# A change to a kernel

A Trainium2 kernel in raw Bass. Each change is traced through the code before it is run; then its result is given, and at the end why.

## The inputs

From the reference program:

~~~python
D_MODEL = 1024
BATCH = 1
SEQ = 256
DEPTH = 2
DEC_BATCH = 8
DEC_SEQ = 8
PAST_LEN = 2048
PAGE_SIZE = 128
POOL_GROUPS = 4
POOL_GROUP_DIM = 128
POOL_WIDTH = POOL_GROUPS * POOL_GROUP_DIM
POOL_WINDOWS = (2, 4, 8, 16)
POOL_BUF = max(POOL_WINDOWS) - 1
POOL_OUT_GROUP = D_MODEL // POOL_GROUPS
CONV_WIDTH = 512
CONV_KERNEL = 31
CONV_BUF = CONV_KERNEL - 1
DN_HEADS = 4
DN_DK = 128
DN_DV = 128
DN_QK = DN_HEADS * DN_DK
DN_V = DN_HEADS * DN_DV
QKV_WIDTH = 2 * DN_QK + DN_V
SHORT_KERNEL = 4
SHORT_BUF = SHORT_KERNEL - 1
CHUNK = 64
N_BRANCH = 3
POOL_OFF = 0
CONV_A_OFF = POOL_OFF + POOL_WIDTH
CONV_B_OFF = CONV_A_OFF + CONV_WIDTH
QKV_OFF = CONV_B_OFF + CONV_WIDTH
Z_OFF = QKV_OFF + QKV_WIDTH
DNA_OFF = Z_OFF + DN_V
DNB_OFF = DNA_OFF + DN_HEADS
GATE_OFF = DNB_OFF + DN_HEADS
IN_COLS = GATE_OFF + N_BRANCH * D_MODEL
D_FF = 2816
N_EXPERTS = 8
TOP_K = 2
D_FF_EXPERT = 1408
N_DENSE = (DEPTH + 1) // 2
N_MOE = DEPTH // 2
DEEPNORM_ALPHA = (2 * DEPTH) ** 0.25
~~~

The reference program's inputs, by name, type and shape:

~~~text
x_prompt: float32 [1, 256, 1024]
x_sample: float32 [8, 8, 1024]
state_pool: float32 [2, 8, 15, 512]
state_conv: float32 [2, 8, 30, 512]
state_qkv_conv: float32 [2, 8, 3, 1536]
state_delta: float32 [2, 8, 4, 128, 128]
w_in: float32 [2, 1024, 6664]
w_pool: float32 [2, 4, 128, 256]
pool_scale: float32 [2, 1024]
w_dw: float32 [2, 31, 512]
b_dw: float32 [2, 512]
conv_ln_g: float32 [2, 512]
conv_ln_b: float32 [2, 512]
w_conv_out: float32 [2, 512, 1024]
w_short: float32 [2, 4, 1536]
a_log: float32 [2, 4]
dt_bias: float32 [2, 4]
dn_norm_g: float32 [2, 128]
w_dn_out: float32 [2, 512, 1024]
w_out: float32 [2, 1024, 1024]
ln1_g: float32 [2, 1024]
ln1_b: float32 [2, 1024]
ffn_wg: float32 [1, 1024, 2816]
ffn_wu: float32 [1, 1024, 2816]
ffn_wd: float32 [1, 2816, 1024]
w_router: float32 [1, 1024, 8]
b_router: float32 [1, 8]
moe_wg: float32 [1, 8, 1024, 1408]
moe_wu: float32 [1, 8, 1024, 1408]
moe_wd: float32 [1, 8, 1408, 1024]
ln2_g: float32 [2, 1024]
ln2_b: float32 [2, 1024]
~~~

## The kernel

This version passes the check below. Parts that the changes do not touch are left out, as marked.

~~~python
import numpy as np
DEPTH, D, SEQ, NSEQ, TS = 2, 1024, 256, 8, 8
T = SEQ + NSEQ * TS
KT = D // 128
H = 4
CK, SK_, PB = 31, 4, 15
CB, SB = CK - 1, SK_ - 1
FT = 11
NE = 8
CAP = 128
ALPHA = (2 * DEPTH) ** 0.25
CHUNK = 64
# ... lines 13 to 50 left out
def build(nc, io):
# ... lines 52 to 57 left out
    with ctx:
# ... lines 59 to 86 left out
        (G, EXT) = lay(TOP, ("G", [128, 24, T], f32))
# ... lines 88 to 90 left out
        (qxp, qxs, qh, qT, kT, vT, Z, S, oT, tp, ts, TEMP) = lay(
            max(E1, E2), ("qxp", [128, 2, SB + SEQ], f32), ("qxs", [128, 2, NSEQ, SB + TS], f32),
            ("qh", [128, 12, NSEQ, SB], f32),
            ("qT", [128, H, T], f32), ("kT", [128, H, T], f32), ("vT", [128, H, T], f32), ("Z", [128, H, T], f32),
            ("S", [128, H, 128], f32), ("oT", [128, H, T], f32),
            ("tp", [128, 12, SB], f32), ("ts", [128, 12, NSEQ, SB], f32))
        (NT, YY, vb, kb, eg, aT, decT, dif, cacc, XX, T1, NN, kd, yb, E3) = lay(
            TEMP, *[(n, [128, H, 128], f32) for n in ("NT", "YY", "vb", "kb", "eg", "aT", "decT")],
# ... lines 99 to 101 left out
        gb, dec, uu, wT, vn, tt = XX, YY, XX, T1, NN, yb
# ... lines 103 to 166 left out
        dmm, d_act, d_dve = sem("dmm"), sem("d_act"), sem("d_dve")
        gb_made, dif_made, kdec_made, eg_made = sem("gb_made"), sem("dif_made"), sem("kdec_made"), sem("eg_made")
        arg_made, dec_made, x0_made, y0_made = sem("arg_made"), sem("dec_made"), sem("x0_made"), sem("y0_made")
        s_zero, rms_sq, rms_sum, rms_inv, o_made = sem("s_zero"), sem("rms_sq"), sem("rms_sum"), sem("rms_inv"), sem("o_made")
        vblk_made = sem("vblk_made")
        fraw_in = [sem(f"fraw_in{i}") for i in range(5)]
        f_hi, f_lo, f_done = sem("f_hi"), sem("f_lo"), sem("f_done")
        f_silu, f_uev, f_dev, f_h = sem("f_silu"), sem("f_uev"), sem("f_dev"), sem("f_h")
        f_hhi, f_hlo, acc_init = sem("f_hhi"), sem("f_hlo"), sem("acc_init")
        rt_done, rt_top, rt_exp, gx_made, gb_done, gb_copied = (
            sem("rt_done"), sem("rt_top"), sem("rt_exp"), sem("gx_made"), sem("gb_done"), sem("gb_copied"))
        xsum, asum, fsum, acc_summed = sem("xsum"), sem("asum"), sem("fsum"), sem("acc_summed")
        ab_made, ab_moved, rt_made, rt_moved = sem("ab_made"), sem("ab_moved"), sem("rt_made"), sem("rt_moved")
        pos_done, flag_made, gate_made = sem("pos_done"), sem("flag_made"), sem("gate_made")
        xt_mm, xt_act, xt_dve = sem("xt_mm"), sem("xt_act"), sem("xt_dve")
        m_raw = [sem(f"m_raw{i}") for i in range(MRAW)]
        m_hi, m_lo, m_done, m_up = sem("m_hi"), sem("m_lo"), sem("m_done"), sem("m_up")
        m_p, m_pt, m_ptc, m_gs, m_gsc, m_row = sem("m_p"), sem("m_pt"), sem("m_ptc"), sem("m_gs"), sem("m_gsc"), sem("m_row")
        tok_zero, tok_sum, tok_out = sem("tok_zero"), sem("tok_sum"), sem("tok_out")
        xg_in = [sem(f"xg_in{j}") for j in range(2)]
        m_g, m_xea, m_xev = sem("m_g"), sem("m_xea"), sem("m_xev")
        m_silu, m_h, m_t, m_thi, m_tlo = sem("m_silu"), sem("m_h"), sem("m_t"), sem("m_thi"), sem("m_tlo")
        m_yhi, m_ylo, m_sc, m_acc = sem("m_yhi"), sem("m_ylo"), sem("m_sc"), sem("m_acc")
        acc_ready = sem("acc_ready")
        block = ctx.enter_context(nc.Block())
        def rows(t):
            return 128 if t < 2 else 64
        def cols(t):
            return slice(128 * t, 128 * t + rows(t))
        def groups_of(u):
            return ["act"] if u < U_YP else ["act"] * 8 if u < U_YC else ["dve"] * 2 if u < U_WO else ["dve"]
        GROUPS = [k for u in range(NU) for k in groups_of(u)]
        FIRST = [sum(len(groups_of(v)) for v in range(u)) for u in range(NU)]
        def evicted(l, g):
            k = GROUPS[g]
            return (evict_act if k == "act" else evict_dve), l * GROUPS.count(k) + GROUPS[:g + 1].count(k)
        def bank_free(eng, l, g):
            n = l * len(GROUPS) + g - 4
            if n >= 0:
                eng.wait_ge(*evicted(*divmod(n, len(GROUPS))))
        def gbank(l, g):
# ... lines 208 to 228 stand in the diff
        PROD = [(t, n, e) for t in range(3) for n, e in products(t)]
        KINDS = [e for _, _, e in PROD]
        def number(l, t, name):
            return l * len(PROD) + [(a, b) for a, b, _ in PROD].index((t, name))
        def consumed(j):
            l, i = divmod(j, len(PROD))
            return (d_act if KINDS[i] == "act" else d_dve), l * KINDS.count(KINDS[i]) + KINDS[:i + 1].count(KINDS[i])
        def read(l, t, name):
            return consumed(number(l, t, name))
        def dbank(j):
            return PS[4 + j % 4]
        SPL, NSPL = {"d": 0, "c": 4, "o": 8, "m": 12, "x1": 20, "x2": 28}, 36
        def split(l, name, i):
            return 8 + l * NSPL + SPL[name] + i + 1
        def x_split(l):
            return 8 if l == 0 else split(l - 1, "x2", 7)
        LNT = [4, 8, 8]
        def ln_at(l, w):
            return l * sum(LNT) + sum(LNT[:w])
        def shifts(l, w):
            return 16 * l + 8 * (w - 1)
        def router_next(l, w):
            return (l, w) == (DEPTH - 1, 1)
        def sqs_at(l, w):
            return ln_at(l, w) - l - (w > 0)
        def conved(l, i):
            return tap_added, tap_at(l, i, CK - 1)
        def tap_at(l, i, k):
            return (4 * l + i) * CK + k + 1
        def e_range(l):
            return (0, 2) if l == 0 else (2, 2 + NE)
        def mwidth(i):
            return FUNIT if i < MG + MU else D
        def m_rest(n):
            return m_lo, n + 1
        def m_loaded(n):
            return m_raw[n % MRAW], (n // MRAW + 1) * 16
        XA0, XV0 = 6, 2
        def overflow(eng):
            eng.wait_ge(flag_made, 1)
            return eng.value_load(flag[0:1, 0:1], min_val=0, max_val=1) > 0
        STEPS = []
        def whole(u):
            return [("part", (u, p)) for p in range(4)] + [("unit", u)]
        for u in range(N_QKV):
            quarters = whole(u)
            STEPS += quarters[:2] + ([("ssq", u - 3)] if 3 <= u < 11 else []) + quarters[2:3]
            STEPS += ([("ab", 1)] if u == 5 else []) + quarters[3:]
            STEPS += ([("qact", u - 1)] if u else []) + [("qconv", u)]
            STEPS += [("ab", 0)] if u == 3 else []
            STEPS += [("root", 0)] if u == 10 else []
        fill = []
        for u in range(U_AB, U_YD - 2):
            if u == U_YP:
                fill += [("dsplit", 0), ("gap", 0), ("gap", 0)]
            if u == U_YC:
                fill += [("csplit", 0), ("gap", 0)]
            fill += whole(u)
            if U_AB <= u < U_POOL and (u - U_AB) % 2:
                fill += [("glu", (u - U_AB) // 2)]
        STEPS += [("qact", 11)] + fill[:8]
        fill = fill[8:]
        def pool_ops(i, part):
            return WINDOWS[i].bit_length() + (2 if part == 0 else 0)
        pools = [("pool", (i, part, s)) for i in range(4) for part in (1, 0) for s in range(pool_ops(i, part))]
        ptaps = [("ptap", (i, k)) for i in range(4) for k in range(CK)]
        LATE = 1.14
        WEIGHT = {"t": 1.93, "x": 0.08, "y": 1.51, "u": 0.88, "w": 0.72, "p": 0.42,
                  "k": 1.18, "v": 1.42, "A": 0.07, "n": 0.38, "s": 1.08}
        def weight(t, n):
            return WEIGHT.get(n[0], 1.0) * (LATE if t == 2 else 1.0)
        def ready(s):
# ... lines 301 to 306 stand in the diff
        queues = [(fill, len(fill), 0.0, total), (pools, len(pools), 14.0, early), (ptaps, len(ptaps), 5, early)]
        for t, n in CHAIN:
            STEPS += [("delta", (t, n))]
# ... lines 310 to 316 stand in the diff
        assert STEPS.index(("pool", (3, 0, 5))) < STEPS.index(("dsplit", 0))
        STEPS += [("delta", (2, "rs"))] + whole(U_YD - 2)
        for i in range(H):
            STEPS += [("delta", (2, f"b{i}")), ("rms", i)] + ([("osplit", i - 1)] if i else [])
        STEPS += [("osplit", H - 1)] + whole(U_YD - 1)
        for i in range(4):
            STEPS += whole(U_YD + i) + ([("mix", 2 * i - 2), ("mix", 2 * i - 1)] if i else [])
        STEPS += [("mix", 6), ("mix", 7)]
        for i in range(8):
            STEPS += ([("vblk", i // 2)] if i % 2 == 0 else []) + whole(U_WO + i) + [("delta", (2, f"s{i // 2}{i % 2}"))]
        STEPS += [("ln", 1)]
        @block.sync
        def _(sp):
            def load_block(l, b):
                n = l * NB + b
                if n >= 3:
                    m, c = divmod(n - 3, NB)
                    sp.wait_ge(w_lo, m * NU + min(2 * c + 2, NU))
                w = min(2, NU - 2 * b)
                sp.dma_start(raw[:, n % 3, 0:w, :], io["w_mix"][l, :, 2 * b:2 * b + w, :]).then_inc(raw_in[n % 3], 16)
            def load_experts(l):
                lo, hi = e_range(l)
                with sp.Fori(lo, hi) as e:
                    for i in range(FU):
                        sp.wait_ge(f_lo, e * FU + (i + 1))
                        k = KT if i < 2 * FT else FT
                        if l == 0:
                            o = i * UNIT if i < 2 * FT else 2 * FT * UNIT + (i - 2 * FT) * FUNIT
                            src = io["w_ffn"][bass.ds(e, 1), :, o:o + k * 128].rearrange("e p n -> p (e n)")
                            dst = fraw[:, i % 5, 0:k * 128]
                        else:
                            w = io["w_moe"][bass.ds(e - lo, 1)].rearrange("e p n -> p (e n)")
                            if i < 2 * FT:
                                o, n, c = (i % 2) * MG * FUNIT, FUNIT, i // 2
                            else:
                                o, n, c = (MG + MU) * FUNIT, D, i - 2 * FT
                            src = w[:, o:o + k * n].rearrange("p (k n) -> p k n", n=n)[:, :, 128 * c:128 * c + 128]
                            dst = fraw[:, i % 5, 0:k * 128].rearrange("p (k n) -> p k n", n=128)
                        sp.dma_start(dst, src).then_inc(fraw_in[i % 5], 16)
            sp.dma_start(X[:, 0:4, :], io["x"][:, 0:4, :]).then_inc(xa_in, 16)
            for l in range(DEPTH):
# ... lines 358 to 386 left out
                sp.wait_ge(*read(l, 1, "s1"))
                sp.dma_start(io["o_delta_p"][l], S[:, :, :]).then_inc(out_done, 16)
                for h in range(H):
                    sp.wait_ge(*read(l, 2, f"s{h}1"))
# ... lines 391 to 411 left out
        def _(pool):
# ... lines 413 to 427 left out
            def tap(l, i, k):
# ... lines 429 to 433 left out
                pool.tensor_tensor(cacc[:, i, :], cacc[:, i, :], G[:, 20 + n % 4, :], ALU.add).then_inc(tap_added, 1)
# ... lines 435 to 485 left out
        def _(act):
# ... lines 487 to 500 left out
            def unit(l, u):
# ... lines 502 to 521 left out
                elif u < U_POOL:
                    i = (u - U_AB) // 2
                    if (u - U_AB) % 2 == 0:
                        act.activation(cxp[:, i, CB:], pr, ACT.Copy, scale=0.5)
                        act.activation(cxs[:, i, :, CB:], sa, ACT.Copy, scale=0.5).then_inc(evict_act, 1)
                    else:
                        if i:
                            act.wait_ge(glu_done, l * 4 + i)
                        act.activation(std[:, :], bank[:, 0:T], ACT.Tanh, scale=0.5).then_inc(evict_act, 1)
# ... lines 531 to 533 left out
                elif u < U_G:
# ... lines 535 to 538 left out
                    act.activation(sq[:, i % 2, :], bank[:, 0:T], ACT.Tanh, scale=0.5).then_inc(evict_act, 1)
                else:
                    act.activation(G[:, u - U_G, :], bank[:, 0:T], ACT.Tanh, scale=0.5).then_inc(evict_act, 1)
            def part(l, u, p):
# ... lines 543 to 548 left out
                for m in (2 * p, 2 * p + 1):
# ... lines 550 to 553 left out
                    act.activation(yb[:, m % 2, :], gbank(l, g)[:, 0:T], ACT.Copy, scale=P(l, "pscale", m))\
                        .then_inc(evict_act, 1)
            def tap(l, i, k):
# ... lines 557 to 562 left out
                dst = cacc[:, i, :] if k == 0 else G[:, 20 + n % 4, :]
                kw = {"bias": P(l, "b_dw", i)} if k == 0 else {}
                f = ACT.Identity if k == 0 else ACT.Copy
                act.activation(dst[:, 0:SEQ], cxp[:, i, k:k + SEQ], f, scale=w, **kw)
                ins = act.activation(dst[:, SEQ:T].rearrange("p (b t) -> p b t", b=NSEQ), cxs[:, i, :, k:k + TS], f,
                                     scale=w, **kw)
# ... lines 569 to 574 left out
            def qact(l, i):
# ... lines 576 to 579 left out
                act.activation(yb[:, i % 2, :], dst, ACT.Tanh, scale=0.5).then_inc(qt_done, 1)
# ... lines 581 to 588 left out
            def ab_part(l, stage):
# ... lines 590 to 599 left out
                link(act.activation(tmp3[:, 1, :, :], tmp3[:, 1, :, :], ACT.Exp, scale=-1.0))
                act.activation(tmp3[:, 1, :, :], tmp3[:, 1, :, :], ACT.Ln, bias=1.0).then_inc(ab_act, 1)
                act.activation(tmp3[:, 2, 0, :], par[:, l, PAR["a_log"][0]:PAR["a_log"][0] + 4], ACT.Exp).then_inc(ab_act, 1)
                act.activation(sc[:, 1, :, :], ab[:, :, 4:8], ACT.Tanh, scale=0.5).then_inc(ab_act, 1)
            def ln(l, w):
# ... lines 605 to 614 left out
                act.activation(std[:, :], PS[7][:, 0:T], ACT.Sqrt, scale=1.0 / (128 * k),
# ... lines 616 to 618 left out
                        act.wait_ge(ln_norm, n0 + m + 1)
                        act.activation(X[:, m, :], X[:, m, :], ACT.Identity, bias=P(l, "ln2_b", m)).then_inc(aff_done, 1)
                    return
                if w == 1 and l == 0:
                    fhead(0, 0)
                    fhead(0, 1)
                elif w == 1:
                    mhead(0)
                    mhead(1)
                    return
                for m in range(k):
                    act.wait_ge(ln_norm, n0 + m + 1)
                    act.activation(Xh[:, m, :], X[:, m, :], ACT.Identity, bias=P(l, ("ln1_b", "ln2_b")[w - 1], m))\
                        .then_inc(split_hi, 1)
            def cnorm(l, stage):
                if stage == 1:
                    for m in range(4):
                        act.wait_ge(ln_norm, ln_at(l, 0) + m + 1)
                        act.activation(cacc[:, m, :], cacc[:, m, :], ACT.Identity, scale=P(l, "cg", m), bias=P(l, "cb", m))\
                            .then_inc(caff_done, 1)
                if stage == 2:
                    for m in range(4):
                        act.wait_ge(caff_done, l * 4 + m + 1)
                        if m < 2:
                            act.activation(sq[:, m, :], cacc[:, m, :], ACT.Tanh, scale=0.5).then_inc(csig, 1)
                if stage == 3:
                    for m in (2, 3):
                        act.wait_ge(csilu, l * 4 + m - 1)
                        act.activation(sq[:, m % 2, :], cacc[:, m, :], ACT.Tanh, scale=0.5).then_inc(csig, 1)
            def dsplit(l):
                act.wait_ge(unit_done, l * NU + U_YP)
                for i in range(4):
                    act.wait_ge(d_made, l * 8 + 2 * i + 2)
                    act.activation(Xh[:, 4 + i, :], dif[:, i, :], ACT.Copy).then_inc(split_hi, 1)
            def csplit(l):
                for m in range(4):
                    act.wait_ge(csilu, l * 4 + m + 1)
                    act.activation(Xh[:, m, :], cacc[:, m, :], ACT.Copy, scale=0.5).then_inc(split_hi, 1)
            def delta(l, t, name):
# ... lines 658 to 664 stand in the diff
                    act.wait_ge(z_done, 4 * (l + 1))
                    for m in range(4):
                        act.wait_ge(ln_cent, ln_at(l, 0) + m + 1)
                        if m >= 2:
                            act.wait_ge(ln_sqs, sqs_at(l, 0) + m - 1)
                        act.activation(sq[:, m % 2, :], cacc[:, m, :], ACT.Square).then_inc(ln_sq, 1)
                elif name == "cv":
                    act.activation(std[:, :], b[:, 0:T], ACT.Sqrt, scale=1.0 / 512, bias=1e-5).then_inc(inc, 1)
                elif name == "rs":
                    act.activation(std[0:8, :], b[0:8, 0:T], ACT.Sqrt, scale=1.0 / 128, bias=1e-6).then_inc(inc, 1)
                elif name == "gc":
                    act.activation(sc[0:r, 3:5, t, :], b[0:r, 0:8].rearrange("p (a h) -> p a h", a=2), ACT.Copy)
                    act.activation(sc[0:r, 5, t, :], b[0:r, 0:4], ACT.Exp)
                    if t:
                        act.wait_ge(*read(l, t - 1, "s1"))
                    act.activation(gs[:, :, :], b[:, 16:48].rearrange("p (h n) -> p h n", h=H), ACT.Exp).then_inc(inc, 1)
# ... lines 681 to 690 stand in the diff
                    if t < 2:
                        act.activation(uu[:, :, :], b4, ACT.Copy).then_inc(inc, 1)
                    else:
                        act.activation(uu[:, :, 0:r], b4, ACT.Copy).then_inc(inc, 1)
                elif name == "w":
                    act.activation(wT[:, :, 0:r], b4, ACT.Copy).then_inc(inc, 1)
                elif name == "v":
                    act.activation(vn[0:r, :, :], b[0:r, :].rearrange("p (h n) -> p h n", h=H), ACT.Copy).then_inc(inc, 1)
                elif name in ("o0", "o1"):
                    c0 = 128 * t + (64 if name == "o1" else 0)
                    act.activation(oT[:, :, c0:c0 + 64], b[:, 0:256].rearrange("p (h n) -> p h n", h=H), ACT.Copy)\
                        .then_inc(inc, 1)
                elif name == "o":
                    act.wait_ge(*read(l, 2, "o"))
                    act.wait_ge(*read(l, 1, "o1"))
                    act.wait_ge(csilu, 4 * (l + 1))
                    for h in range(H):
                        if h >= 2:
                            act.wait_ge(rms_sum, l * 2 + h - 1)
                        act.activation(sq[:, h % 2, :], oT[:, h, :], ACT.Square).then_inc(rms_sq, 1)
            def rms(l, h):
                act.wait_ge(o_made, l * 4 + h + 1)
                act.activation(Xh[:, 4 + h, :], oT[:, h, :], ACT.Copy).then_inc(split_hi, 1)
            def mix(l, m):
                act.wait_ge(mix_done, l * 8 + m + 1)
                act.activation(Mh[:, m, :], G[:, m, :], ACT.Copy).then_inc(split_hi, 1)
            def fhead(e, i):
                w = UNIT if i < 2 * FT else FUNIT
                act.wait_ge(fraw_in[i % 5], e * (FU // 5 * 16) + (i // 5 + 1) * 16)
                act.wait_ge(f_done, e * FU + (i + 1))
                act.activation(fh[:, i % 3, 0:w], fraw[:, i % 5, 0:w], ACT.Copy).then_inc(f_hi, 1)
            def ffn(l):
                lo, hi = e_range(l)
                def hhead(e, j):
                    if l == 0:
                        act.wait_ge(f_uev, e * FT + (2 + j + 1))
                    else:
                        act.wait_ge(f_h, (e - lo) * FT + (j + 1))
                    act.activation(Hh[:, j, :], hf[:, j % 2, :], ACT.Copy).then_inc(f_hhi, 1)
# ... lines 730 to 766 left out
            def experts():
# ... lines 768 to 774 left out
                act.activation(rk[:, 2], rk[:, 2], ACT.Exp).then_inc(rt_exp, 1)
# ... lines 776 to 785 left out
                def y_head(e):
# ... lines 787 to 789 left out
                    for c in range(2):
                        act.activation(yh[e % 2][:, 512 * c:512 * c + 512], PS[6 + c][:, :], ACT.Copy, scale=gslot[:, e:e + 1])\
# ... lines 792 to 869 left out
        def _(pe):
# ... lines 871 to 937 left out
            def ln(l, w):
                k, n0 = 8, ln_at(l, w)
                if w == 1:
                    pe.wait_ge(*read(l, 2, "s31"))
# ... lines 942 to 950 left out
            def delta(l, t, name):
                j, r = number(l, t, name), rows(t)
                if j % len(PROD) >= 4:
# ... lines 954 to 961 left out
                if name == "cm":
# ... lines 963 to 965 left out
                elif name == "cv":
# ... lines 967 to 983 left out
                elif name == "gc":
# ... lines 985 to 990 left out
                elif name == "R":
                    for h in heads:
                        ins = pe.matmul(out4(h, 128, r), gb[0:r, h, :], cum, start=True, stop=True)
                elif name in ("kt", "vt"):
                    if name == "kt":
                        pe.wait_ge(*read(l, 0, "n7"))
                        pe.wait_ge(qs_done, (l + 1) * 12)
                    src = kT if name == "kt" else vT
                    for h in heads:
                        ins = pe.transpose(out4(h, r, 128), src[:, h, cs], C("ident"))
                elif name == "G":
                    for h in heads:
                        ins = pe.matmul(out4(h, r, r), kT[:, h, cs], kT[:, h, cs], start=True, stop=True)
                elif name == "A":
                    pe.wait_ge(*read(l, 0, "n3"))
                    for h in heads:
                        ins = pe.matmul(out4(h, r, r), kT[:, h, cs], qT[:, h, cs], start=True, stop=True)
                elif name == "NT":
                    pe.wait_ge(*read(l, t, "G"))
                    for h in heads:
                        ins = pe.transpose(out4(h, r, r), NN[0:r, h, 0:r], C("ident", r)[:, 0:r])
                elif name[0] == "t" :
                    s = int(name[1])
                    if s == 1:
                        pe.wait_ge(x0_made, l * 3 + t + 1)
                        pe.wait_ge(*read(l, t, "NT"))
                    else:
                        pe.wait_ge(*read(l, t, f"x{s - 1}"))
                    for h in heads:
                        ins = pe.matmul(out4(h, r, r), NT[0:r, h, 0:r], XX[0:r, h, 0:r], start=True, stop=True)
                elif name[0] in "xy":
                    if name[1] == "1":
                        pe.wait_ge(y0_made, l * 3 + t + 1)
                    pe.wait_ge(*read(l, t, "t" + name[1]))
                    for h in heads:
                        a, c = (YY, T1) if name[0] == "x" else (T1, YY)
                        ins = pe.matmul(out4(h, r, r), a[0:r, h, 0:r], c[0:r, h, 0:r], start=True, stop=True)
                elif name == "u":
                    pe.wait_ge(*read(l, t, "y5" if t < 2 else "y2"))
                    for h in heads:
                        if t < 2:
                            ins = pe.matmul(out4(h, r, 128), YY[0:r, h, 0:r], vb[0:r, h, :], start=True, stop=True)
                        else:
                            ins = pe.matmul(out4(h, 128, r), vb[0:r, h, :], YY[0:r, h, 0:r], start=True, stop=True)
                elif name == "w":
                    for h in heads:
                        ins = pe.matmul(out4(h, 128, r), kb[0:r, h, :], YY[0:r, h, 0:r], start=True, stop=True)
                elif name in ("p0", "p1"):
                    c = int(name[1])
                    pe.wait_ge(*read(l, t, "w"))
                    if (t, c) == (0, 0):
                        pe.wait_ge(s_zero, l + 1)
                    else:
                        pe.wait_ge(*(read(l, t, "s0") if c else read(l, t - 1, "s1")))
                    for h in heads:
                        ins = pe.matmul(out4(h, 128, 128), wT[:, h, :], S[:, h, :], start=True, stop=True)
                elif name in ("o0", "o1"):
                    c = int(name[1])
                    q = slice(64 * c, 64 * c + 64)
                    for h in heads:
                        pe.matmul(out4(h, 128, 64), S[:, h, :], eg[:, h, q], start=(h == 0), stop=False, skip_group_check=True)
                    pe.wait_ge(*read(l, t, f"p{c}"))
                    for h in heads:
                        ins = pe.matmul(out4(h, 128, 64), vn[q, h, :], aT[q, h, q], start=False, stop=(h == H - 1),
                                        skip_group_check=True)
                elif name in ("s0", "s1"):
                    q = slice(64 * int(name[1]), 64 * int(name[1]) + 64)
                    for h in heads:
                        ins = pe.matmul(out4(h, 128, 128), kd[q, h, :], vn[q, h, :], start=True, stop=True)
                elif name == "p":
                    pe.wait_ge(*read(l, t, "w"))
                    pe.wait_ge(ss_in, 16 * (l + 1))
                    pe.wait_ge(*read(l, t, "A"))
                    for h in heads:
                        for i in range(NSEQ):
                            ins = pe.matmul(b[:, 16 * (8 * h + i):16 * (8 * h + i) + 16], Ss[:, h, i, :],
                                            wT[:, h, :].rearrange("p (a i n) -> p a i n", a=2, i=NSEQ)[:, :, i, :],
                                            start=True, stop=True)
                elif name == "v":
                    pe.wait_ge(*read(l, t, "p"))
                    for h in heads:
                        ins = pe.transpose(out4(h, r, 128), uu[:, h, 0:r], C("ident"))
                elif name == "o":
                    pe.wait_ge(*read(l, t, "v"))
                    for h in heads:
                        ins = pe.matmul(out4(h, 128, 64), vn[0:64, h, :], aT[0:64, h, 0:64], start=True, stop=True)
                else:
                    h, half = int(name[1]), int(name[2])
                    if half == 0:
                        pe.wait_ge(vblk_made, l * 4 + h + 1)
                    ins = pe.matmul(b[:, :], kd[0:64, h, :], vblk[:, 4 * half:4 * half + 4, :], start=True, stop=True)
                ins.then_inc(dmm, 1)
            def router(l):
                eight(wrt, PS[6], shifts(l, 2) - KT, rt_made)
                for q in range(6):
                    t, half = divmod(q, 2)
                    for k in range(4):
                        ins = pe.transpose(PS[q][0:rows(t), 128 * k:128 * k + 128], X[:, 4 * half + k, cols(t)], C("ident"))
                    ins.then_inc(xt_mm, 1)
                    if q == 1:
                        router_tokens()
# ... lines 1092 to 1292 left out
        def _(dve):
# ... lines 1294 to 1433 left out
            def cnorm(l, stage):
                n0 = ln_at(l, 0)
                if stage == 0:
                    dve.wait_ge(*read(l, 2, "cv"))
# ... lines 1438 to 1457 left out
            def decays_along(l, t):
                r = rows(t)
                dve.wait_ge(ab_dve, 2 * l + 2)
                if t:
                    dve.wait_ge(*read(l, t - 1, "p1"))
                dve.tensor_copy(gb[0:r, :, :], along(sc[0:r, 0, t, :], 128)).then_inc(gb_made, 1)
            def delta(l, t, name):
                j, r = number(l, t, name), rows(t)
                b = dbank(j)
                n4 = {"kt": 128, "vt": 128, "p0": 128, "p1": 128, "s0": 128, "s1": 128}.get(name, r)
                b4 = b[:, 0:4 * n4].rearrange("p (h n) -> p h n", h=H)
                p = "s" if t == 2 else "p"
                inc = consumed(j)[0]
                if dict(products(t))[name] == "dve" and name != "A":
                    dve.wait_ge(dmm, j + 1)
                def scal(i):
                    return sc[0:r, i, t, :]
                def lev(s, n="lev"):
                    o = CON[n][0] + 128 * s
                    return over(con[0:r, o:o + r], H)
                if name[0] == "n":
                    i = int(name[1])
                    dst = (qT if i < 4 else kT)[:, i % 4, :]
                    dve.wait_ge(qs_done, l * 12 + i + 1)
                    dve.scalar_tensor_tensor(out=dst, in0=dst, scalar=128 ** -0.5 if i < 4 else 1.0, in1=b[:, 0:T],
                                             op0=ALU.mult, op1=ALU.mult).then_inc(inc, 1)
                elif name == "rs":
                    dve.wait_ge(*read(l, t, "rs"))
                    dve.reciprocal(rstd[0:8, :], std[0:8, :]).then_inc(rms_inv, 1)
                elif name[0] == "b":
                    h = int(name[1])
                    dve.wait_ge(*read(l, 2, "o"))
                    dve.scalar_tensor_tensor(out=oT[:, h, :], in0=oT[:, h, :], scalar=P(l, "dn_g"), in1=b[:, 0:T],
                                             op0=ALU.mult, op1=ALU.mult).then_inc(inc, 1)
                elif name == "cm":
                    for m in range(4):
                        dve.wait_ge(*conved(l, m))
                        ins = dve.scalar_tensor_tensor(out=cacc[:, m, :], in0=b[:, 0:T], scalar=-1.0 / 512,
                                                       in1=cacc[:, m, :], op0=ALU.mult, op1=ALU.add)
                        if m < 3:
                            ins.then_inc(ln_cent, 1)
                    link(ins)
# ... lines 1500 to 1514 stand in the diff
                    dve.tensor_tensor(kb[0:r, :, :], b4[0:r], along(scal(6), 128), ALU.mult)
                    dve.tensor_tensor(kd[0:r, :, :], b4[0:r], along(scal(7), 128), ALU.mult).then_inc(inc, 1)
                elif name == "vt":
                    dve.tensor_tensor(vb[0:r, :, :], b4[0:r], along(scal(2), 128), ALU.mult).then_inc(inc, 1)
                    dve.wait_ge(dec_made, l * 3 + t + 1)
                    link(dve.scalar_tensor_tensor(out=dec[0:r, :, 0:r], in0=dec[0:r, :, 0:r], scalar=-1.0,
                                                  in1=over(C("strict_" + p, r), H), op0=ALU.mult, op1=ALU.mult))
                    link(dve.tensor_tensor(dec[0:r, :, 0:r], dec[0:r, :, 0:r], along(scal(1), r), ALU.mult))
                elif name == "G":
                    dve.tensor_tensor(NN[0:r, :, 0:r], b4[0:r], dec[0:r, :, 0:r], ALU.mult).then_inc(inc, 1)
                    dve.wait_ge(*read(l, t, "G"))
                    link(dve.tensor_tensor(XX[0:r, :, 0:r], NN[0:r, :, 0:r], lev(0), ALU.mult))
# ... lines 1527 to 1532 stand in the diff
                    dve.tensor_tensor(dst, qT[:, :, cols(t)], eg[:, :, 0:r], ALU.mult)
                    dve.wait_ge(dmm, j + 1)
                    dve.tensor_tensor(aT[0:r, :, 0:r], b4[0:r], decT[0:r, :, 0:r], ALU.mult).then_inc(inc, 1)
                elif name == "NT":
                    dve.wait_ge(*read(l, t, "NT"))
                    link(dve.tensor_tensor(YY[0:r, :, 0:r], NT[0:r, :, 0:r], lev(0, "lev0t"), ALU.mult))
                    dve.tensor_tensor(YY[0:r, :, 0:r], YY[0:r, :, 0:r], over(C("ident", r)[:, 0:r], H), ALU.add)\
                        .then_inc(y0_made, 1)
                elif name[0] == "t":
                    dve.tensor_tensor(T1[0:r, :, 0:r], b4[0:r], lev(int(name[1])), ALU.mult).then_inc(inc, 1)
                elif name[0] in "xy":
                    m = XX if name[0] == "x" else YY
                    s = int(name[1])
                    if s == 1:
                        dve.wait_ge(x0_made if name[0] == "x" else y0_made, l * 3 + t + 1)
                    elif name[0] == "y":
                        dve.wait_ge(*read(l, t, f"y{s - 1}"))
                    dve.tensor_tensor(m[0:r, :, 0:r], m[0:r, :, 0:r], b4[0:r], ALU.add).then_inc(inc, 1)
                elif name in ("p0", "p1"):
                    q = slice(64 * int(name[1]), 64 * int(name[1]) + 64)
                    dve.wait_ge(*read(l, t, "u"))
                    dve.tensor_tensor(vn[q, :, :], uu[q, :, :], b4[q], ALU.subtract).then_inc(inc, 1)
                elif name == "o1":
                    decays_along(l, t + 1)
                elif name in ("s0", "s1"):
                    c = int(name[1])
                    for h in range(H):
                        ins = dve.scalar_tensor_tensor(out=S[:, h, :], in0=S[:, h, :], scalar=gs[:, h, c:c + 1],
                                                       in1=b4[:, h, :], op0=ALU.mult, op1=ALU.add)
                    ins.then_inc(inc, 1)
                    dve.wait_ge(*read(l, t, name))
                elif name == "p":
                    dve.wait_ge(*read(l, t, "u"))
                    both = b[:, :].rearrange("p (h i a n) -> p h i a n", h=H, i=NSEQ, a=2)
                    at = [a.rearrange("p h (i n) -> p h i n", i=NSEQ) for a in (uu[:, :, 0:r], oT[:, :, cols(t)])]
                    dve.tensor_copy(at[1], both[:, :, :, 1, :])
                    dve.tensor_tensor(at[0], at[0], both[:, :, :, 0, :], ALU.subtract).then_inc(inc, 1)
                elif name == "o":
                    dve.wait_ge(*read(l, t, "p"))
                    dve.tensor_tensor(oT[:, :, cols(t)], oT[:, :, cols(t)], b4, ALU.add).then_inc(inc, 1)
                elif name == "v":
                    dve.wait_ge(*read(l, t, "v"))
                elif name[0] == "s":
                    h, half = int(name[1]), int(name[2])
                    q = slice(4 * half, 4 * half + 4)
                    dve.tensor_tensor(Ss[:, h, q, :], Ss[:, h, q, :], b[:, :].rearrange("p (n d) -> p n d", n=4), ALU.add)\
                        .then_inc(inc, 1)
            def vblk_of(l, h):
                dve.wait_ge(dmm, number(l, 2, f"s{h}0"))
# ... lines 1582 to 1584 left out
            def rms(l, h):
                dve.wait_ge(*read(l, 2, f"b{h}"))
# ... lines 1587 to 1600 left out
            def part(l, u, p):
# ... lines 1602 to 1605 left out
                for m in (2 * p, 2 * p + 1):
                    dve.wait_ge(*evicted(l, FIRST[U_YP] + m))
                    dve.scalar_tensor_tensor(out=G[:, m, :], in0=G[:, m, :], scalar=1.0, in1=yb[:, m % 2, :],
                                             op0=ALU.add, op1=ALU.mult).then_inc(yp_done, 1)
            def branch(l, u, gate0, last_branch):
# ... lines 1611 to 1613 left out
                for i in range(2):
                    g = FIRST[u] + i
                    m = 2 * (u - (U_YD if last_branch else U_YC)) + i
                    dve.scalar_tensor_tensor(out=tt[:, i, :], in0=G[:, gate0 + m, :], scalar=1.0, in1=gbank(l, g)[:, 0:T],
                                             op0=ALU.add, op1=ALU.mult).then_inc(evict_dve, 1)
                    dve.wait_ge(*evicted(l, g))
                    ins = dve.tensor_tensor(G[:, m, :], G[:, m, :], tt[:, i, :], ALU.add)
# ... lines 1621 to 1624 left out
            def mix(l, m):
                dve.wait_ge(split_hi, split(l, "m", m))
                dve.tensor_tensor(Ml[:, m, :], G[:, m, :], Mh[:, m, :].bitcast(f32), ALU.subtract).then_inc(split_lo, 1)
# ... lines 1628 to 1770 left out
                            if c < 2:
                                dve.wait_ge(m_up, 2 * e + c + 1)
                            else:
                                dve.wait_ge(m_done, e * MN + MG + MU)
                            w = min(512, FUNIT - 512 * c)
                            s = slice(512 * c, 512 * c + w)
                            dve.tensor_tensor(sg1[:, s], sg1[:, s], PS[3 + c][:, 0:w], ALU.mult).then_inc(m_h, 1)
                        for c in range(3):
                            if c == 1:
                                mlo(n + 3)
                            k = min(4, FT - 4 * c)
                            dve.wait_ge(m_thi, e * 3 + (c + 1))
                            dve.tensor_tensor(hTl[:, 4 * c:4 * c + k, :],
                                              PS[3 + c][:, 0:128 * k].rearrange("p (k n) -> p k n", k=k),
                                              hTh[:, 4 * c:4 * c + k, :].bitcast(f32), ALU.subtract).then_inc(m_tlo, 1)
                        if e < NE - 2:
                            turned(e, 0)
                            turned(e, 1)
                y_rest(NE - 1)
                for m in range(8):
                    add(NE // 2 - 1, m)
                dve.wait_ge(m_acc, 4 * NE)
            for m in range(KT):
                dve.wait_ge(split_hi, m + 1)
                dve.tensor_tensor(Xl[:, m, :], X[:, m, :], Xh[:, m, :].bitcast(f32), ALU.subtract).then_inc(split_lo, 1)
                if m % 4 == 3:
                    wrest(m // 4)
            dve.wait_ge(par_in, 16)
            for l in range(DEPTH):
                for kind, x in STEPS:
                    if kind == "part":
                        part(l, *x)
                    elif kind == "unit":
                        unit(l, x)
                    elif kind == "qconv":
                        qconv(l, x)
                    elif kind == "qact":
                        qact(l, x)
                    elif kind == "glu":
# ... lines 1810 to 1815 stand in the diff
                        pool(l, *x)
                    elif kind == "cnorm":
                        cnorm(l, x)
                    elif kind == "dsplit":
                        dsplit(l)
                    elif kind == "csplit":
                        csplit(l)
                    elif kind == "ln":
                        ln(l, x)
                    elif kind == "delta":
                        if x == (0, "gc"):
                            if l:
                                dve.wait_ge(out_done, l * NOUT * 16)
                            dve.memset(S[:, :, :], 0.0).then_inc(s_zero, 1)
                        delta(l, *x)
                    elif kind == "osplit":
                        osplit(l, x)
                    elif kind == "vblk":
                        vblk_of(l, x)
                    elif kind == "rms":
                        rms(l, x)
                    elif kind == "mix":
                        mix(l, x)
                if l == 0:
                    acc_start(l)
                    ffn(l)
                else:
                    router(l)
                    experts(l)
                    with dve.If(overflow(dve)):
                        dve.wait_ge(asum, 2 * (KT - 1))
                        acc_start(l)
                        for m in range(KT):
                            dve.wait_ge(split_hi, split(l, "x1", m))
                            dve.tensor_tensor(Xl[:, m, :], X[:, m, :], Xh[:, m, :].bitcast(f32), ALU.subtract)\
                                .then_inc(split_lo, 1)
                        gates_everywhere()
                        ffn(l)
                dve.sem_inc(acc_ready, 1)
# ... lines 1855 to 1878 left out
    put("before", np.tile((np.arange(NE)[None, :] < np.arange(NE)[:, None]).astype(np.float32).ravel(), (128, 1)))
# ... lines 1880 to 1956 left out
~~~

## The check

Each version is built for the chip and then run in the instruction-level simulator with its race detector on. The run must end, and the outputs must be finite and agree with the reference within bounds. A version can fail by a data race, a semaphore race, a deadlock, NaN or inf, wrong values, a read of memory that it has not written, or a refusal by the build. The simulator fills memory that was never written with NaN and refuses most reads of bytes that still belong to an earlier tile.

## Change 1, to the kernel above

~~~diff
--- before.py
+++ after.py
@@ -208,21 +208,21 @@
             return PS[(l * len(GROUPS) + g) % 4]
         def products(t):
             n = [[(f"n{i}", "dve")] if t == 0 else [] for i in range(8)]
-            out = n[4] + n[5] + [("gc", "act"), ("R", "dve")] + n[6] + n[7] + [("kt", "dve"), ("vt", "dve"), ("G", "dve"), ("NT", "act")]
+            out = [("gc", "act"), ("R", "act")] + n[4] + n[5] + n[6] + n[7]
+            out += [("kt", "dve"), ("vt", "dve")] + ([("cm", "dve")] if t == 2 else []) + [("G", "dve"), ("NT", "act")]
             if t == 2:
-                out = out[:4] + [("cm", "dve")] + out[4:] + [("cv", "act")]
+                out += [("cv", "act")]
             top = 5 if t < 2 else 2
             for s in range(1, top + 1):
                 out += [(f"t{s}", "dve")] + (n[0] if s == 1 else n[3] if s == 2 else [])
                 out += ([(f"x{s}", "dve")] if s < top else []) + (n[1] if s == 1 else [])
                 out += [(f"y{s}", "dve")] + (n[2] if s == 1 else [])
-                out += [("A", "dve")] if s == 2 else []
             if t < 2:
-                out += [("u", "act"), ("w", "act")]
+                out += [("u", "act"), ("A", "dve"), ("w", "act")]
                 for c in range(2):
                     out += [(f"p{c}", "dve"), (f"o{c}", "act"), (f"s{c}", "dve")]
             else:
-                out += [("u", "act"), ("w", "act"), ("p", "dve"), ("v", "act"), ("o", "dve")]
+                out += [("u", "act"), ("A", "dve"), ("w", "act"), ("p", "dve"), ("v", "act"), ("o", "dve")]
                 out += [("rs", "act")] + [(f"b{h}", "dve") for h in range(H)]
                 out += [(f"s{h}{b}", "dve") for h in range(H) for b in range(2)]
             return out
@@ -301,6 +301,7 @@
             if s[0] == "pool":
                 return ("unit", U_POOL + s[1][0]) in STEPS
             return s[1][1] > 0 or ("glu", s[1][0]) in STEPS
+        PRODUCTS = [((t, n), e) for t, n, e in PROD]
         CHAIN = [(t, n) for t, n, _ in PROD if n != "rs" and not (t == 2 and n[0] in "bs")]
         total, done = sum(weight(t, n) for t, n in CHAIN), 0.0
         early = sum(weight(t, n) for t, n in CHAIN if t < 2)
@@ -310,7 +311,10 @@
             if t == 2 and n in ("cv", "t1", "y1", "t2"):
                 STEPS += [("cnorm", ("cv", "t1", "y1", "t2").index(n))]
             done += weight(t, n)
+            act_next = CHAIN.index((t, n)) + 1 < len(CHAIN) and dict(PRODUCTS)[CHAIN[CHAIN.index((t, n)) + 1]] == "act"
             for todo, count, lo, hi in queues:
+                if todo is ptaps and act_next:
+                    continue
                 while todo and count - len(todo) < count * (done - lo) / (hi - lo) and (todo is fill or ready(todo[0])):
                     STEPS += [todo.pop(0)]
         assert not fill and not pools and not ptaps
@@ -658,7 +662,7 @@
                 j, r = number(l, t, name), rows(t)
                 b = dbank(j)
                 b4 = b[:, 0:4 * r].rearrange("p (h n) -> p h n", h=H)
-                if dict(products(t)).get(name) == "act" or name == "R":
+                if dict(products(t)).get(name) == "act":
                     act.wait_ge(dmm, j + 1)
                 inc = consumed(j)[0]
                 if name == "cm":
@@ -681,10 +685,10 @@
                     act.wait_ge(dif_made, l * 3 + t + 1)
                     act.activation(sc[0:r, 7, t, :], sc[0:r, 7, t, :], ACT.Exp).then_inc(kdec_made, 1)
                 elif name == "R":
-                    act.activation(eg[:, :, 0:r], b4, ACT.Exp).then_inc(eg_made, 1)
                     act.wait_ge(arg_made, l * 3 + t + 1)
-                    act.activation(dec[0:r, :, 0:r], dec[0:r, :, 0:r], ACT.Exp, scale=-1.0)
-                    act.activation(decT[0:r, :, 0:r], decT[0:r, :, 0:r], ACT.Exp).then_inc(dec_made, 1)
+                    act.activation(dec[0:r, :, 0:r], dec[0:r, :, 0:r], ACT.Exp, scale=-1.0).then_inc(dec_made, 1)
+                    act.activation(eg[:, :, 0:r], b4, ACT.Exp).then_inc(inc, 1)
+                    act.activation(decT[0:r, :, 0:r], decT[0:r, :, 0:r], ACT.Exp).then_inc(eg_made, 1)
                 elif name == "NT":
                     act.activation(NT[0:r, :, 0:r], b4[0:r], ACT.Copy).then_inc(inc, 1)
                 elif name == "u":
@@ -1500,15 +1504,13 @@
                     dve.sem_inc(ln_cent, 1)
                     dve.sem_inc(inc, 1)
                 elif name == "gc":
-                    if t == 0:
-                        decays_along(l, 0)
                     dve.wait_ge(*read(l, t, "gc"))
                     dve.tensor_tensor(scal(7), scal(4), scal(3), ALU.subtract).then_inc(dif_made, 1)
                     link(dve.tensor_tensor(scal(6), scal(1), scal(5), ALU.mult))
                 elif name == "R":
-                    dve.wait_ge(eg_made, l * 3 + t + 1)
+                    dve.wait_ge(dmm, j + 1)
                     link(dve.tensor_tensor(decT[0:r, :, 0:r], b4[0:r], along(scal(3), r), ALU.subtract))
-                    dve.tensor_scalar(dec[0:r, :, 0:r], decT[0:r, :, 0:r], 0.0, None, ALU.max).then_inc(inc, 1)
+                    dve.tensor_scalar(dec[0:r, :, 0:r], decT[0:r, :, 0:r], 0.0, None, ALU.max)
                     dve.tensor_scalar(decT[0:r, :, 0:r], decT[0:r, :, 0:r], 0.0, None, ALU.min).then_inc(arg_made, 1)
                 elif name == "kt":
                     dve.wait_ge(kdec_made, l * 3 + t + 1)
@@ -1527,6 +1529,7 @@
                     dve.tensor_tensor(XX[0:r, :, 0:r], XX[0:r, :, 0:r], over(C("ident", r)[:, 0:r], H), ALU.add)\
                         .then_inc(x0_made, 1)
                 elif name == "A":
+                    dve.wait_ge(eg_made, l * 3 + t + 1)
                     link(dve.tensor_tensor(decT[0:r, :, 0:r], decT[0:r, :, 0:r], over(C("cum_" + p, r), H), ALU.mult))
                     dve.wait_ge(*read(l, 0, "n3"))
                     dst = eg[:, :, :] if t < 2 else wT[:, :, 64:128]
@@ -1810,6 +1813,7 @@
                         glu(l, x)
                     elif (kind, x) == ("ab", 1):
                         ab_part(l)
+                        decays_along(l, 0)
                     elif kind == "root":
                         root(l)
                     elif kind == "pool":
~~~

### Trace

1. Hunks in order.
 - `products`: `gc`, `R` go to the front. `R` becomes an `act` product. `A` moves from behind `y2` to between `u` and `w`. This renumbers dmm, d_act, d_dve and banks `PS[4 + j % 4]`.
 - STEPS: `PRODUCTS`, `act_next`; `ptaps` are skipped before an act product.
 - ACT wait test: the special case for `R` goes.
 - ACT `R`: arg_made first, `dec` Exp with dec_made, `eg` Exp with d_act, `decT` Exp with eg_made.
 - DVE `gc`: `decays_along(l, 0)` leaves. DVE `R`: waits on dmm, no d_dve increment.
 - DVE `A`: waits on eg_made.
 - DVE `("ab", 1)`: gains `decays_along(l, 0)`, which writes gb (= XX) and increments gb_made.

2. Does the R bank get two readers at once, or early reuse? DVE reads b4 after `dve.wait_ge(dmm, j + 1)` and increments arg_made two operations later. ACT reads b4 for `eg` only after `act.wait_ge(arg_made, l * 3 + t + 1)`. The release is now d_act on that `eg` Exp, behind both reads. KINDS counts R under act, and ACT issues gc, R, NT in PROD order, so the counts match. This closes.

3. Are dec and decT guarded? `dec` Exp increments dec_made. DVE `vt` waits for 1, 2, 3 at l=0 before it scales dec. decT is exponentiated last and raises eg_made to 1, 2, 3, then 4, 5, 6 in layer 1. DVE `A` waits for `l * 3 + t + 1` before touching decT or eg. The Trainium skill gives ScalarE a strict FIFO queue, and eg is the operation ahead of the incrementing one. The old dec/decT pair relied on the same form. For reuse, ACT writes eg at t=1 after dmm of R(1), behind the matmuls of o1(0), since MATMULs complete in program order. This closes.

4. Does the early gb write collide? At t=0, gb is XX. Its next writer is DVE itself in `G`, after dmm of G, hence after R's matmuls have read gb. `decays_along` waits `ab_dve, 2 * l + 2` directly after `ab_part`. No printed XX user other than gc, which reads gb, lies between u=5 and R. The ab_part body is left out; the old call needed the same count. This closes on the printed lines.

5. Do the schedule asserts hold? ptaps have hi = early. With the printed weights early is about 64.6 and total about 87.5. At o1 of t=1 the next product is s1 (dve), so all but two or three taps are popped. s1 and gc of t=2 skip, because gc and R are act. R of t=2 is followed by kt (dve), fraction above 1, so the rest pop, before cm, which needs `conved`. Taps use G[20..23]. Fill progress then is near 0.76, around gate unit 18, so gate 20 has probably not been evicted yet (unit bounds are left out). For t=2 the order gc, R, kt, vt, cm, G, NT, cv equals the old one, so the cm/cv handshake is unchanged.

6. New heads of the chain: gc takes PS[4] and R takes PS[5] at j=0, 1, where n4, n5 stood. The n products presumably followed the root result, while gc need not. Which bank ssq uses and what PE waits for there is left out, so nothing is decided here.

7. A at t=2. It writes `wT[:, :, 64:128]` (= T1, columns 64 up). y2 reads T1 columns 0:64, and ACT `w` writes 0:64, so they are disjoint. PE `p` has `pe.wait_ge(*read(l, t, "A"))` before it reads wT. PE `o` follows p. Closed by that line.

8. A at t=0 and t=1. DVE executes `dst = eg[:, :, :]` and `dve.tensor_tensor(dst, qT[:, :, cols(t)], eg[:, :, 0:r], ALU.mult)`, rewriting eg in place. Its reader is PE o0: `pe.matmul(out4(h, 128, 64), S[:, h, :], eg[:, h, q], start=(h == 0), ...)`. Which wait stands between?
 - In the old order A preceded t3..y5, and PE `u` waits `read(l, t, "y5")`, a d_dve count above A's. That closed it.
 - In the new order the tail is t5, y5, u, A, w, p0, o0, s0. The y5 count is one below A's, so u no longer covers A.

9. The remaining PE waits are tested.
 - PE `A` waits on n3 of t=0 only, and its own matmuls say nothing about the DVE write.
 - `w` has no printed wait of its own.
 - `p0` waits `read(l, t, "w")`, a d_act count. ACT `w` waits only dmm and copies the bank, with nothing from DVE's A.
 - `p0` also waits s_zero at t=0 or s1 of t-1 at t=1, both older than A.
 - Bank reuse at distance four gives w: t5, p0: y5, o0: u (d_act), s0: A. The first reuse that covers A is s0, one product late.
 - In `o0`, `pe.wait_ge(*read(l, t, f"p{c}"))` would cover A, but it stands after the four S × eg matmuls. It protects vn and aT only.

10. Could fill steps between w and o0 order it? About 2.5 fill steps fall per unit of weight, so one to three parts sit there. Their PE waits concern weight halves and banks. Sync waits w_lo in whole units, and the lookahead bodies are left out. A low half for a part may well have been made before A, so this is no dependable edge. The leading lines 954 to 961 of PE `delta` are also left out, and the verdict does not assume a wait on A there. For o1 the p1 matmuls waited for s0, behind A, so only o0 is exposed, four times over two layers.

11. Weighing. R's handshake, the early gb and the tap schedule close. t=2 closes by the explicit wait on A in `p`. What stays open is DVE's in-place write of eg in A at t=0, 1 against PE's read in o0: different engines, same SBUF bytes, and no printed semaphore between them. A race detector would meet it at the first o0 of layer 0, before any value comparison. PE usually arrives later in time, so values alone might survive. The forecast is a data race on eg, with the unseen waits as the doubt.

Verdict before the run: it fails with a data race (chance of passing: 14 in 100).

### Result

The version failed with a data race.

~~~text
RaceCondition: Single-core race (core 0)
READ(eg_94) without proper synchronization with prior op WRITE(eg_94) which is DVE instruction #212, but this READ is only synchronized with DVE instructions through #207.
Prior Instruction I-16125 : DVE TensorTensor wait:S[d_dve]>=15 out=[dt.float32@eg_94_set:[[512, 128], [1, 512]]] in=[dt.float32@qT_82_set:[[1280, 128], [320, 4], [1, 128]], dt.float32@eg_94_set:[[512, 128], [1, 512]]] op=AluOpType.mult 
Current Instruction I-7113 :  PE Matmult wait:S[d_act]>=4 out=[dt.float32@ps4_set:[[512, 128], [1, 64]]] in=[dt.float32@eg_94_set:[[512, 128], [1, 64]], dt.float32@S_86_set:[[512, 128], [1, 128]]] start_tensor_calc=True stop_tensor_calc=False tile_size=(128, 128) tile_position=(0, 0) 
~~~

## Trying a fix

Steps 8 and 9 name this fault: DVE #212 is A's in-place eg write at t=0, while o0 carries only u's bank release, d_act >= 4, and knows DVE through #207. The move of A set it off. PE needs A's d_dve count before S × eg.

~~~diff
--- before.py
+++ after.py
@@ -1052,4 +1052,6 @@
                     c = int(name[1])
                     q = slice(64 * c, 64 * c + 64)
+                    if c == 0:
+                        pe.wait_ge(*read(l, t, "A"))
                     for h in heads:
                         pe.matmul(out4(h, 128, 64), S[:, h, :], eg[:, h, q], start=(h == 0), stop=False, skip_group_check=True)
~~~

The wait puts the eg write of A before o0 at t=0 and t=1; o1 follows in PE order, and t=2 has its own wait in p. DVE issues A before p0 and needs nothing from o0 for it, so no cycle arises. No count changes. The remaining risk is a fault hidden behind the first: the early gc and R banks or the early gb write in layer 1, where left-out lines matter. Chance of passing: 80 in 100.

The patched version passed the check.

The run confirms that the wait on A ahead of the S × eg matmuls cures the fault; the patched version was not run on a chip. The wait supplies only an order that the data needs, since o0 reads A's output, and it gives up nothing that the change set out to do. The run tested the whole change together, so it proves neither the gb move nor the new chain heads alone. No other printed place needs mending.

## Why change 1 failed

Engines are ordered only through semaphores, as the Trainium skill's big-picture page says, so a read on PE of what DVE wrote needs a wait that the write is ordered before: one for its own count or a later one, or one reached through another engine's waits.

In the kernel before the change, A stood ahead of y5 in the shared d_dve count. PE `u` waits for y5, and that wait covered A for `o0`, which follows in PE order. After the move the y5 count is one below A's, and no wait ahead of the S × eg matmuls of `o0` reaches A. A chip could then read eg before the multiplication and give wrong outputs (not run).

The trace in hindsight. The forecast was right, and steps 8 and 9 decided it.

Recounted: `early` is 64.6 and `total` 87.5; two taps remain after o1; fill progress at R of t=2 is 0.76.

Step 10's doubts, about an edge through the fill steps and about the left-out lines 954 to 961, and step 11's about unseen waits are settled for this o0: the run showed no such edge. Steps 4, 5, 6 and 10 rested partly on left-out lines; the gb move, the gate bound and the new heads are supported only by the patched version's pass.

To carry over. When a product is moved later in a shared chain, list each reader of what it writes on another engine, and check that some wait before that read, directly or through another engine, still orders it after the product's write. A wait that covered it only because a later product on the same engine was awaited may no longer do so.
